# A change to a kernel

A Trainium2 kernel in Tile. Each change is traced through the code before it is run; then its result is given, and at the end why.

## The inputs

From the reference program:

~~~python
D_MODEL = 1024
BATCH = 1
SEQ = 256
DEPTH = 2
HEAD_DIM = 64
A_Q_HEADS = 8
A_KV_HEADS = 2
WINDOW = 128
B_HEADS = 8
WIN_ROWS = 8
WIN_COLS = 16
QCOLS = 16
KCOLS = QCOLS + WIN_COLS
C_Q_HEADS = 8
C_KV_HEADS = 2
A_Q = A_Q_HEADS * HEAD_DIM
A_KV = A_KV_HEADS * HEAD_DIM
B_W = B_HEADS * HEAD_DIM
C_Q = C_Q_HEADS * HEAD_DIM
C_KV = C_KV_HEADS * HEAD_DIM
BRANCH_WIDTH = A_Q
N_BRANCH = 3
IN_SIZES = (A_Q, A_KV, A_KV, B_W, B_W, B_W, C_Q, C_KV, C_KV, N_BRANCH * D_MODEL)
N_IN = A_Q + 2 * A_KV + 3 * B_W + C_Q + 2 * C_KV + N_BRANCH * D_MODEL
D_FF = 2816
META = 16
BLOCK = 128
PAD_FRONT = BLOCK - META
GRID_W = 64
ROPE_THETA = 10000.0
EPS = 1e-6
NEG = -1e30
kernel_name = "hybrid_gated_window_neighbourhood_axial_encoder"
_drawn_inputs = setup_inputs
def setup_inputs(seed: int = 0) -> dict:
    key = jax.random.key(seed)
    ks = jax.random.split(key, 17)
    f32 = jnp.float32
    def nrm(k, shape, scale):
        return jax.random.normal(k, shape, f32) * scale
    def gain(k, shape):
        return 1.0 + 0.02 * jax.random.normal(k, shape, f32)
    return {
        "x": nrm(ks[0], (BATCH, SEQ, D_MODEL), 1.0),
        "meta_tokens": nrm(ks[1], (META, D_MODEL), 1.0),
        "ffn1_norm": gain(ks[2], (DEPTH, D_MODEL)),
        "ffn1_w_in": nrm(ks[3], (DEPTH, D_MODEL, 2 * D_FF), D_MODEL ** -0.5),
        "ffn1_w_out": nrm(ks[4], (DEPTH, D_FF, D_MODEL), D_FF ** -0.5),
        "mix_norm": gain(ks[5], (DEPTH, D_MODEL)),
        "w_in": nrm(ks[6], (DEPTH, D_MODEL, N_IN), D_MODEL ** -0.5),
        "sink_a": nrm(ks[7], (DEPTH, A_Q_HEADS), 0.5),
        "rpb_b": nrm(ks[8], (DEPTH, B_HEADS, 2 * WIN_ROWS - 1, 2 * WIN_COLS - 1), 0.1),
        "qnorm_c": gain(ks[9], (DEPTH, HEAD_DIM)),
        "knorm_c": gain(ks[10], (DEPTH, HEAD_DIM)),
        "w_branch": nrm(ks[11], (DEPTH, N_BRANCH, BRANCH_WIDTH, D_MODEL), BRANCH_WIDTH ** -0.5),
        "w_out": nrm(ks[12], (DEPTH, D_MODEL, D_MODEL), D_MODEL ** -0.5),
        "ffn2_norm": gain(ks[13], (DEPTH, D_MODEL)),
        "ffn2_w_in": nrm(ks[14], (DEPTH, D_MODEL, 2 * D_FF), D_MODEL ** -0.5),
        "ffn2_w_out": nrm(ks[15], (DEPTH, D_FF, D_MODEL), D_FF ** -0.5),
        "final_norm": gain(ks[16], (D_MODEL,)),
    }
def setup_inputs(seed=0):
    import zlib
    import numpy as np
    out = dict(_drawn_inputs(seed))
    spreads = {}
    factors = {'ffn1_norm': 4.481,
     'mix_norm': 8.0,
     'sink_a': 8.0,
     'rpb_b': 4.945,
     'qnorm_c': 8.0,
     'knorm_c': 8.0,
     'ffn2_norm': 4.929,
     'final_norm': 2.86}
    for name, (base, spread) in spreads.items():
        noise = np.random.default_rng([zlib.crc32(name.encode()), seed]).standard_normal(out[name].shape)
        drawn = base * np.exp(spread * noise) if base else spread * noise
        out[name] = __import__('jax').numpy.asarray(drawn.astype(out[name].dtype))
    for name, factor in factors.items():
        out[name] = (out[name] * factor).astype(out[name].dtype)
    return out
~~~

## The kernel

This version passes the check below. Parts that the changes do not touch are left out, as marked.

~~~python
import math
from contextlib import ExitStack
import numpy as np
import concourse.bass as bass
import concourse.tile as tile
from concourse import mybir
from concourse._compat import with_exitstack
F32 = mybir.dt.float32
F32R = mybir.dt.float32r
AF = mybir.ActivationFunctionType
ALU = mybir.AluOpType
AX = mybir.AxisListType.X
PSUM = bass.MemoryType.PSUM
D = 1024
DFF = 2816
DEPTH = 2
META = 16
GRID = 256
T = GRID + META
ROWS, COLS = 4, 64
HD = 64
EPS = 1e-6
NEG = -1e30
A_Q, A_KV = 0, 512
B_Q, B_K, B_V = 768, 1280, 1792
C_Q, C_KV = 2304, 2816
GATES = 3072
def _constants():
    tok = np.arange(T)
    grid = tok < GRID
    col = np.where(grid, tok // ROWS, tok - GRID)
    row = np.where(grid, tok % ROWS, -1)
    pos = np.where(grid, META + row * COLS + col, tok - GRID)
    p = np.arange(128)
    d = p % HD
    def angles(position, freq_index, dim):
        inv = (10000.0 ** (-(np.arange(0, dim, 2) / dim))).astype(np.float32)
        return (position[None, :].astype(np.float32) * inv[freq_index][:, None]).astype(np.float32)
# ... lines 39 to 47 left out
    def window(qpos):
        ok = (np.abs(qpos[:, None] - pos[None, :]) <= 128) | ~grid[None, :]
        return np.where(ok, 0.0, NEG)
    mask_a = [window(pos[i * 128:(i + 1) * 128]) for i in range(2)]
    mask_am = window(np.tile(pos[GRID:], 8))
    mask_b = []
    for i in range(2):
        qc = 32 * i + 31 - p // ROWS
        kc = np.tile(24 * i + np.arange(40), ROWS)
        start = np.clip(qc - 8, 0, COLS - 16)
        ok = (kc[None, :] >= start[:, None]) & (kc[None, :] < start[:, None] + 16)
        mask_b.append(np.concatenate([np.where(ok, 0.0, NEG), np.zeros((128, META))], axis=1))
    head = p // META
    eye = np.eye(128)
# ... lines 62 to 72 left out
def encoder_kernel(ctx: ExitStack, tc: tile.TileContext, x, meta_tokens, ffn1_norm, ffn1_w_in, ffn1_w_out,
# ... lines 74 to 76 left out
    PE, ACT, DVE, POOL = nc.tensor, nc.scalar, nc.vector, nc.gpsimd
    _, where = _constants()
    NCONST = consts.shape[1]
    RAW, SPLIT, PTS = 4, 4, 4
    const = ctx.enter_context(tc.tile_pool(name="const", bufs=1))
    big = ctx.enter_context(tc.tile_pool(name="big", bufs=1))
    wts = ctx.enter_context(tc.tile_pool(name="wts", bufs=2))
    sb = ctx.enter_context(tc.tile_pool(name="sb", bufs=2))
    ps = ctx.enter_context(tc.tile_pool(name="ps", bufs=1, space=PSUM))
    counter = [0]
    def nm(s):
        counter[0] += 1
        return f"{s}{counter[0]}"
    def scr():
        return sb.tile([128, 2, T], F32, name=nm("scr"), tag="scr", bufs=5)
    def acc_tile():
        return ps.tile([128, 2, 512], F32, name=nm("acc"), tag="acc", bufs=2)
    def bank(tag, bufs=1):
        return ps.tile([128, 512], F32, name=nm(tag), tag=tag, bufs=bufs)
    def bc(ap, n):
        return ap[:, None, :].to_broadcast([ap.shape[0], n, ap.shape[1]])
    flip_copy = [0]
    def late_dma(dst, src):
        tc.keep_in_program_order(nc.sync.dma_start(dst, src))
    def evac(dst, src):
        flip_copy[0] ^= 1
        if flip_copy[0]:
            ACT.copy(dst, src)
        else:
            DVE.tensor_copy(dst, src)
    cst = const.tile([128, NCONST], F32, name="cst")
    n_id = where["ident"][1]
    ACT.dma_start(cst[:, :n_id], consts[:, :n_id])
    def C(name):
        a, b = where[name]
        return cst[:, a:b]
    ident, heads = C("ident"), C("heads")
    ones = const.tile([128, 128], F32, name="ones")
    POOL.memset(ones, 1.0)
    cc = const.tile([128, 4], F32, name="cc")
    for i, v in enumerate((1.5, HD * EPS, -1.0)):
        POOL.memset(cc[:, i:i + 1], v)
    h = big.tile([128, 8, T], F32, name="h")
    def wide():
        return sb.tile([128, 4, T], F32, name=nm("p"), tag="p", bufs=3)
    def qk(*shape, dt=F32):
        n = math.prod(shape)
        t = sb.tile([128, 1408], dt, name=nm("qk"), tag="qk", bufs=6)[:, :n]
        names = " ".join("abcd"[:len(shape)])
        return t.rearrange(f"p ({names}) -> p {names}", **dict(zip("abcd", shape)))
    norm1 = sb.tile([128, 128], F32, name="norm1", tag="dg", bufs=2)[:16]
    ACT.dma_start(norm1, ffn1_norm.rearrange("l (k p) -> (l k) p", p=128))
    pt = bank("s", 3)
    for _ in range(10):
        PE.matmul(pt[:, :128], ones, ones, start=True, stop=True)
    m_nat = qk(D)[:META]
    ACT.dma_start(m_nat, meta_tokens)
    x_nat = [wide().rearrange("p k t -> p (k t)")[:, :D] for _ in range(2)]
    for half in range(2):
        for i in range(2):
            nc.sync.dma_start(x_nat[i][:, half * 512:(half + 1) * 512],
                              x[0, i * 128:(i + 1) * 128, half * 512:(half + 1) * 512])
    pt = bank("pv")
    gcol = const.tile([128, 60], F32, name="gcol")
    PE.transpose(pt[:, :16], norm1, ident[:16, :16])
    DVE.tensor_copy(gcol[:, :16], pt[:, :16])
    pt = bank("pv")
    for k in range(8):
        PE.transpose(pt[:, k * META:(k + 1) * META], m_nat[:, k * 128:(k + 1) * 128], ident[:META, :META])
    DVE.tensor_copy(h[:, :, GRID:], pt[:, :8 * META].rearrange("p (k t) -> p k t", k=8))
    def load_pair(j):
        pt = bank("s", 3)
        for i in range(2):
            for k in range(2):
                c0 = (2 * j + k) * 128
                PE.transpose(pt[:, (2 * i + k) * 128:(2 * i + k + 1) * 128], x_nat[i][:, c0:c0 + 128], ident)
        hv = h[:, 2 * j:2 * j + 2, :GRID].rearrange("p k (c r) -> p k c r", r=ROWS)
        pv = pt.rearrange("p (i k r c) -> p k c i r", i=2, k=2, r=2)
        for k in range(2):
            g = gcol[:, 2 * j + k:2 * j + k + 1]
            xv = x32[:, 2 * j + k, :GRID].rearrange("p (c i r) -> p c i r", i=2, r=2)
            if k:
                DVE.tensor_scalar(xv, pv[:, k], g, None, op0=ALU.mult)
            else:
                ACT.activation(xv, pv[:, k], AF.Copy, scale=g)
        for i in range(2):
            (DVE.tensor_copy if i else ACT.copy)(hv[:, :, :, 2 * i:2 * i + 2], pv[:, :, :, i])
    gshuf = const.tile([128, 4], F32, name="gshuf")
    swap16 = [(i + 16) % 32 for i in range(32)]
    sink = const.tile([128, DEPTH, 8], F32, name="sink")
    sinks_tg = const.tile([128, 2, DEPTH * 8], F32, name="sinks_tg")
    def unit(nk, loads, pairs=False, turned=False):
        n = nk * 256
        raw = wts.tile([128, 1024], F32, name=nm("raw"), tag="raw", bufs=RAW)
        hi = wts.tile([128, 1024], F32R, name=nm("hi"), tag="hi", bufs=SPLIT)
        lo = wts.tile([128, 1024], F32R, name=nm("lo"), tag="lo", bufs=SPLIT)
        for dst, src in loads:
            nc.sync.dma_start(dst(raw[:, :n]), src)
        if turned:
            order = "k g t" if pairs else "k t g"
            rv, hv, lv = (t[:, :n].rearrange(f"p ({o} {c}) -> p k t g a b c", k=nk, t=2, g=2, a=2, b=2)
                          for t, o, c in ((raw, order, "b a c"), (hi, "k t g", "a b c"), (lo, "k t g", "a b c")))
            for g in range(2):
                for b in range(2):
                    ts = slice(None) if pairs else 0
                    h_, r_, l_ = hv[:, :, ts, g, :, b], rv[:, :, ts, g, :, b], lv[:, :, ts, g, :, b]
                    ACT.copy(h_, r_)
                    DVE.tensor_tensor(l_, r_, h_.bitcast(F32), op=ALU.subtract)
            if not pairs:
                hv, rv, lv = (t[:, :n].rearrange("p (k c) -> p k c", k=nk)[:, :, 128:] for t in (hi, raw, lo))
                ACT.copy(hv, rv)
                DVE.tensor_tensor(lv, rv, hv.bitcast(F32), op=ALU.subtract)
        elif pairs:
            rv = raw[:, :n].rearrange("p (k g t c) -> p k g t c", g=2, t=2, c=HD)
            hv = hi[:, :n].rearrange("p (k t g c) -> p k t g c", g=2, t=2, c=HD)
            lv = lo[:, :n].rearrange("p (k t g c) -> p k t g c", g=2, t=2, c=HD)
            for g in range(2):
                ACT.copy(hv[:, :, :, g], rv[:, :, g])
                DVE.tensor_tensor(lv[:, :, :, g], rv[:, :, g], hv[:, :, :, g].bitcast(F32), op=ALU.subtract)
        else:
            ACT.copy(hi[:, :n], raw[:, :n])
            DVE.tensor_tensor(lo[:, :n], raw[:, :n], hi[:, :n].bitcast(F32), op=ALU.subtract)
        return (hi[:, :n].rearrange("p (k c) -> p k c", k=nk), lo[:, :n].rearrange("p (k c) -> p k c", k=nk))
    def plain(w, r0, nk, c0, turned=False):
        units = []
        while nk:
            n = min(nk, 4)
            units.append(unit(n, [(lambda t, n=n: t.rearrange("p (k c) -> p k c", k=n),
                                   w[r0:r0 + n * 128, c0:c0 + 256].rearrange("(k p) c -> p k c", p=128))],
                              turned=turned))
            r0 += n * 128
            nk -= n
        return units
    def head_pairs(w, c0, half, turned=False):
        units = []
        for r0 in (0, 512):
            loads = []
            for g in range(2):
                src = w[r0:r0 + 512, c0 + g * 256 + half * 128:c0 + g * 256 + half * 128 + 128]
                loads.append((lambda t, g=g: t.rearrange("p (k g c) -> p k g c", k=4, g=2)[:, :, g, :],
                              src.rearrange("(k p) c -> p k c", p=128)))
            units.append(unit(4, loads, pairs=True, turned=turned))
        return units
    def branch_rows(w, c0, paired):
        if not paired:
            return plain(w, 0, 4, c0)
        src = w[:, c0:c0 + 256].rearrange("(g t p) c -> g p t c", g=2, t=4)
        return [unit(4, [(lambda t, g=g: t[g * HD:(g + 1) * HD].rearrange("p (k c) -> p k c", k=4), src[g])
                         for g in range(2)])]
    def mm(acc, units, xh, xl, xk, n, tiles=(0, 1)):
        rows = [(hi, lo, kk) for hi, lo in units for kk in range(hi.shape[1])]
        for k, (hi, lo, kk) in enumerate(rows):
            if isinstance(xh, list):
                rh, rl = xh[k // 4][:, k % 4, :n], xl[k // 4][:, k % 4, :n]
            else:
                rh, rl = xh[:, xk + k, :n], xl[:, xk + k, :n]
            for m in tiles:
                o = acc[:, m, :n]
                a, b = hi[:, kk, m * 128:(m + 1) * 128], lo[:, kk, m * 128:(m + 1) * 128]
                PE.matmul(o, a, rh, start=k == 0, stop=False)
                PE.matmul(o, a, rl, start=False, stop=False)
                PE.matmul(o, b, rh, start=False, stop=k == len(rows) - 1)
    def residual(mp, units, xh, xl, n, nxt):
        a = acc_tile()
        if isinstance(nxt, Final) and mp == 3:
            for m in range(2):
                mm(a, units, xh, xl, 0, n, (m,))
                hv = h[:, 6 + m, :n]
                DVE.scalar_tensor_tensor(hv, a[:, m, :n], 0.5, hv, op0=ALU.mult, op1=ALU.add)
                nxt.tile(6 + m, n)
            return
        mm(a, units, xh, xl, 0, n)
        hv = h[:, 2 * mp:2 * mp + 2, :n]
        DVE.scalar_tensor_tensor(hv, a[:, :, :n], 0.5, hv, op0=ALU.mult, op1=ALU.add)
        if nxt is not None:
            nxt.pair(mp, n)
    def split(hi, lo, src):
        ACT.copy(hi, src)
        DVE.tensor_tensor(lo, src, hi.bitcast(F32), op=ALU.subtract)
    def rsqrt(dst, v, tmp):
        ACT.activation(dst, v, AF.Sqrt)
        DVE.reciprocal(dst, dst)
        DVE.tensor_tensor(tmp, dst, dst, op=ALU.mult)
        DVE.tensor_tensor(tmp, tmp, v, op=ALU.mult)
        DVE.scalar_tensor_tensor(tmp, tmp, -0.5, cc[:, :1].to_broadcast(list(tmp.shape)), op0=ALU.mult, op1=ALU.add)
        DVE.tensor_tensor(dst, dst, tmp, op=ALU.mult)
    class Norm:
        def __init__(self, g0):
            self.g0 = g0
            self.xh = big.tile([128, 8, T], F32R, name=nm("xh"), tag="xh")
            self.xl = big.tile([128, 8, T], F32R, name=nm("xl"), tag="xl")
            self.ss = big.tile([128, 2, T], F32, name=nm("ss"), tag="ss")
        def pair(self, j, n, whole=None):
            for k in (2 * j + 1, 2 * j) if whole is None else ():
                g = gcol[:, self.g0 + k:self.g0 + k + 1]
                if k % 2:
                    DVE.tensor_scalar(self.xh[:, k, :n], h[:, k, :n], g, None, op0=ALU.mult)
                else:
                    ACT.activation(self.xh[:, k, :n], h[:, k, :n], AF.Copy, scale=g)
                DVE.scalar_tensor_tensor(self.xl[:, k, :n], h[:, k, :n], g, self.xh[:, k, :n].bitcast(F32),
                                         op0=ALU.mult, op1=ALU.subtract)
            if whole is not None:
                k = slice(2 * j, 2 * j + 2)
                ACT.copy(self.xh[:, k, :n], whole[:, k, :n])
                DVE.tensor_tensor(self.xl[:, k, :n], whole[:, k, :n], self.xh[:, k, :n].bitcast(F32), op=ALU.subtract)
            dst = (scr() if j else self.ss)[:, :, :n]
            ACT.activation(dst, h[:, 2 * j:2 * j + 2, :n], AF.Square)
            if j:
                ss = self.ss[:, :, :n]
                DVE.tensor_tensor(ss, ss, dst, op=ALU.add)
        def finish(self, n):
            pt = bank("s", 3)
            DVE.tensor_tensor(self.ss[:, 0, :n], self.ss[:, 0, :n], self.ss[:, 1, :n], op=ALU.add)
            PE.matmul(pt[:, :n], ones, self.ss[:, 0, :n], start=True, stop=True)
            r = big.tile([128, T], F32, name=nm("rstd"), tag="rstd", bufs=1)
            t = scr()
            DVE.tensor_scalar(t[:, 0, :n], pt[:, :n], 1.0 / D, EPS, op0=ALU.mult, op1=ALU.add)
            rsqrt(r[:, :n], t[:, 0, :n], t[:, 1, :n])
            return r
    def other_gains():
        grows = sb.tile([128, 128], F32, name="grows", tag="dg", bufs=2)[:44]
        for i, g in enumerate((mix_norm, ffn2_norm)):
            late_dma(grows[16 * i:16 * i + 16], g.rearrange("l (k p) -> (l k) p", p=128))
        late_dma(grows[32:40], final_norm.rearrange("(k p) -> k p", p=128))
        for i, g in enumerate((qnorm_c, knorm_c)):
            late_dma(grows[40 + 2 * i:42 + 2 * i].rearrange("l (r d) -> l r d", r=2),
                     g[:, None, :].to_broadcast([DEPTH, 2, HD]))
        pt = bank("pv")
        PE.transpose(pt[:, :44], grows, ident[:44, :44])
        DVE.tensor_copy(gcol[:, 16:], pt[:, :44])
        DVE.stream_shuffle(gshuf, gcol[:, 56:60], swap16)
    def ffn(w1, w2, norm, nxt, n, first=None):
        r = rb = None
        for half, (k0, nk) in enumerate(((0, 12), (12, 10))):
            hh = big.tile([128, 12, T], F32R, name=nm("hh"), tag="hh")
            hl = big.tile([128, 12, T], F32R, name=nm("hl"), tag="hl")
            for j in range(nk // 2):
                if r is None and first is not None:
                    ga = first
                else:
                    ga = acc_tile()
                    mm(ga, plain(w1, 0, 8, (k0 + 2 * j) * 128), norm.xh, norm.xl, 0, n)
                if r is None:
                    r = norm.finish(n)
                    rb = bc(r[:, :n], 2)
                ua = acc_tile()
                mm(ua, plain(w1, 0, 8, DFF + (k0 + 2 * j) * 128), norm.xh, norm.xl, 0, n)
                g = scr()[:, :, :n]
                gate, up = ga[:, :, :n], ua[:, :, :n]
                if half == 0 and j == 0:
                    u = scr()[:, :, :n]
                    ACT.copy(g, gate)
                    ACT.copy(u, up)
                    gate, up = g, u
                DVE.tensor_tensor(g, gate, rb, op=ALU.mult)
                ACT.activation(g, g, AF.Silu)
                DVE.tensor_tensor(g, g, rb, op=ALU.mult)
                DVE.tensor_tensor(g, up, g, op=ALU.mult)
                split(hh[:, 2 * j:2 * j + 2, :n], hl[:, 2 * j:2 * j + 2, :n], g)
            if first is not None and not half:
                other_gains()
            for mp in range(4):
                residual(mp, plain(w2, k0 * 128, nk, mp * 256), hh, hl, n, nxt if half else None)
    def small(shape=(128, 8)):
        return sb.tile(list(shape), F32, name=nm("sm"), tag="sm", bufs=14)
    def scores(p, i, s, den, mx, add, start, scale):
        n = s.shape[1]
        if scale is None:
            DVE.tensor_tensor_reduce(p[:, i, :n], s, add, -0.125, start, op0=ALU.add, op1=ALU.min,
                                     accum_out=mx[:, i:i + 1])
            ACT.activation(p[:, i, :n], p[:, i, :n], AF.Exp, bias=mx[:, i:i + 1], scale=-1.0,
                           accum_out=den[:, i:i + 1])
        else:
            DVE.tensor_reduce(mx[:, i:i + 1], s, axis=AX, op=ALU.max)
            DVE.scalar_tensor_tensor(mx[:, i:i + 1], mx[:, i:i + 1], scale, cc[:, 2:3], op0=ALU.mult, op1=ALU.mult)
            ACT.activation(p[:, i, :n], s, AF.Exp, bias=mx[:, i:i + 1], scale=scale, accum_out=den[:, i:i + 1])
    def add_sinks(den, mx, sinks, n):
        e = small()
        DVE.tensor_tensor(e[:, :n], sinks, mx[:, :n], op=ALU.add)
        ACT.activation(e[:, :n], e[:, :n], AF.Exp)
        DVE.tensor_tensor(den[:, :n], den[:, :n], e[:, :n], op=ALU.add)
    def normalise(p, den):
        n = p.shape[1]
        DVE.reciprocal(den[:, :n], den[:, :n])
        DVE.tensor_tensor(p, p, den[:, :n, None].to_broadcast([128, n, p.shape[2]]), op=ALU.mult)
    def backwards(ap, blocks):
        return bass.AP(tensor=ap.tensor, offset=ap.offset + 127, ap=[list(ap.ap[0]), [128, blocks], [-1, 128]])
    def weighted(pv, vm, pmt, both, of_tile):
        for t in range(4 if vm is not None else 0):
            PE.matmul(pv[:, t * 128:(t + 1) * 128], vm[:, t * 128:(t + 1) * 128], pmt, start=t == 0, stop=False)
        for t, pts in enumerate(both):
            for kt in range(2):
                for g in range(2):
                    a, b = of_tile(t, g, kt, pts)
                    PE.matmul(pv[g * HD:(g + 1) * HD, t * 128:(t + 1) * 128], a, b,
                              start=vm is None and kt == 0, stop=kt == 1 and (vm is None or t == 3))
    def spread_meta(dst, src):
        DVE.tensor_tensor(dst, src, C("head_of")[:, :, None].to_broadcast([128, 8, HD]), op=ALU.mult)
    def stack_q(qs, src):
        n = src.shape[2]
        for g in range(2):
            own, other = slice(g * HD, (g + 1) * HD), slice((1 - g) * HD, (2 - g) * HD)
            dst = qs[:, g, :, :n]
            ACT.copy(dst[own], src[own])
            DVE.tensor_tensor(dst[other], src[own], dst[own].bitcast(F32), op=ALU.subtract)
    def stack_k(src):
        ks = qk(4, T, dt=F32R)
        for g in range(2):
            own, other = slice(g * HD, (g + 1) * HD), slice((1 - g) * HD, (2 - g) * HD)
            for rows in (own, other):
                ACT.copy(ks[rows, g, :], src[own])
            for rows in (own, other):
                DVE.tensor_tensor(ks[rows, 2 + g, :], src[own], ks[own, g, :].bitcast(F32), op=ALU.subtract)
        return ks
    def v_prep(vt, meta_queries):
        vrep = sb.tile([128, 8, META], F32, name=nm("vrep"), tag="vrep", bufs=1)
        ACT.copy(vrep, vt[:, None, GRID:].to_broadcast([128, 8, META]))
        pt = bank("s", 3)
        for i in range(2):
            PE.transpose(pt[:, i * 128:(i + 1) * 128], vt[:, i * 128:(i + 1) * 128], ident)
        PE.transpose(pt[:, 256:384], vrep.rearrange("p a b -> p (a b)"), ident)
        v01 = sb.tile([128, 2, 128], F32, name=nm("v01"), tag="v01", bufs=2)
        DVE.tensor_copy(v01, pt[:, :256].rearrange("p (a b) -> p a b", a=2))
        vm = sb.tile([128, 8, HD], F32, name=nm("vm"), tag="vm", bufs=2)
        vv = pt[:, 256:384].rearrange("p (g d) -> p g d", g=2)
        for t in range(4):
            DVE.tensor_tensor(vm[:, 2 * t:2 * t + 2, :], vv,
                              C("head_of")[:, 2 * t:2 * t + 2, None].to_broadcast([128, 2, HD]), op=ALU.mult)
        v16 = None
        if meta_queries:
            PE.transpose(pt[:META, 384:512], vt[:, GRID:], ident)
            v16 = sb.tile([META, 128], F32, name=nm("v16"), tag="v16", bufs=1)
            DVE.tensor_copy(v16, pt[:META, 384:512])
        return v01, vm.rearrange("p h d -> p (h d)"), v16
    def grouped(br, q, kk, vt, oh, ol, masks, mask_m, sinks, sink_m, rq, meta_queries):
        v01, vm, v16 = v_prep(vt, meta_queries)
        if rq is None:
            sinks, nsink = sinks
        def products(qi, half, pm):
            p, mx, den = wide(), small(), small()
            for i in range(4):
                t, g = 2 * half + i // 2, i % 2
                s = bank("s", 3)[:, :T]
                for part in range(2):
                    PE.matmul(s, q[half][:, g, i // 2, qi * 128:(qi + 1) * 128], kk[:, 2 * part + g, :],
                              start=part == 0, stop=part == 1)
                if rq is None:
                    scores(p, i, s, den, mx, masks[qi], nsink[:, 2 * t + g:2 * t + g + 1], None)
                else:
                    c = qi * 8 + 2 * t + g
                    scores(p, i, s, den, mx, None, None, rq[:, c:c + 1])
            if rq is None:
                add_sinks(den, mx, sinks[:, 4 * half:4 * half + 4], 4)
            normalise(p[:, :, :GRID], den)
            DVE.tensor_tensor(pm[:, 4 * half:4 * half + 4], p[:, :, GRID:],
                              den[:, :4, None].to_broadcast([128, 4, META]), op=ALU.mult)
            return p
        def turned(p):
            both = []
            for t2 in range(2):
                pt = bank("s", 3)
                for g in range(2):
                    for kt in range(2):
                        PE.transpose(pt[:, (2 * g + kt) * 128:(2 * g + kt + 1) * 128],
                                     p[:, 2 * t2 + g, kt * 128:(kt + 1) * 128], ident)
                pts = sb.tile([128, 512], F32, name=nm("pts"), tag="pts", bufs=PTS)
                ACT.copy(pts, pt)
                both.append(pts)
            return both
        def values(qi, pm, both):
            pmt = sb.tile([128, 128], F32, name=nm("pmt"), tag="pmt", bufs=2)
            pt = bank("s", 3)
            PE.transpose(pt[:, :128], pm.rearrange("p a b -> p (a b)"), ident)
            DVE.tensor_copy(pmt, pt[:, :128])
            pv = bank("pv")
            weighted(pv, vm, pmt, both, lambda t, g, kt, pts: (
                v01[:, kt, g * HD:(g + 1) * HD], pts[:, (2 * g + kt) * 128:(2 * g + kt + 1) * 128]))
            sl = (slice(None), slice(4 * br, 4 * br + 4), slice(qi * 128, (qi + 1) * 128))
            split(oh[sl], ol[sl], pv.rearrange("p (t q) -> p t q", t=4))
        def meta_products():
            qm = sb.tile([128, 2, 2, HD], F32R, name=nm("qm"), tag="qm", bufs=1)
            POOL.memset(qm.bitcast(F32), 0.0)
            for g in range(2):
                for half in range(2):
                    ACT.copy(qm[:, g, g, half * 32:half * 32 + 32].rearrange("p (t j) -> p t j", t=2),
                             q[half][:, g, :, GRID:])
            s = bank("s", 3)[:, :T]
            for g in range(2):
# ... lines 465 to 467 left out
            p = sb.tile([128, 1, T], F32, name=nm("pq"), tag="pq", bufs=1)
            den, mx = small(), small()
            nsm = None
            if rq is None:
                nsm = small()[:, :1]
                DVE.tensor_tensor(nsm, sink_m, cc[:, 2:3], op=ALU.mult)
            scores(p, 0, s, den, mx, mask_m, nsm, None if rq is None else rq[:, 16:17])
            if rq is None:
                add_sinks(den, mx, sink_m, 1)
            normalise(p[:, 0:1, :], den)
            return p
        last = None
        for qi in range(2):
            pm = sb.tile([128, 8, META], F32, name=nm("pm"), tag="pm", bufs=2)
            done = []
            for half in range(2):
                p = products(qi, half, pm)
                if last is not None:
                    last()
                yield
# ... lines 488 to 491 left out
        last()
        if not meta_queries:
            return
        yield
        pt = bank("s", 3)
        for kt in range(2):
            PE.transpose(pt[:, kt * 128:(kt + 1) * 128], p[:, 0, kt * 128:(kt + 1) * 128], ident)
        PE.transpose(pt[:META, 256:384], p[:, 0, GRID:], ident)
        pts = sb.tile([128, 512], F32, name=nm("pts"), tag="pts", bufs=PTS)
        evac(pts[:, :256], pt[:, :256])
        evac(pts[:META, 256:384], pt[:META, 256:384])
        yield
        pv = bank("pv")
        for g in range(2):
            o = pv[g * HD:(g + 1) * HD, :HD]
# ... lines 507 to 513 left out
    KB, KH = 176, 88
    def bias_load(l, qi):
        raw = qk(8, KB)
        POOL.memset(raw[:, :, 160:], 0.0)
        for a in range(4):
            for kr in range(4):
                off = l * 8 * 465 + (kr + a + 4) * 31 - (16 if qi == 0 else 24)
                src = bass.AP(tensor=rpb_b.tensor, offset=rpb_b.offset + off, ap=[[1, 32], [465, 8], [1, 40]])
                nc.sync.dma_start(raw[a::4, :, kr * 40:(kr + 1) * 40], src)
        DVE.scalar_tensor_tensor(raw, raw, 8.0, bc(C(f"mask_b{qi}"), 8), op0=ALU.mult, op1=ALU.add)
        return raw
    def neighbourhood(biases, q, kb, vb, oh, ol, meta_queries):
        vk = []
        for qi in range(2):
            for kt in range(2):
# ... lines 529 to 531 left out
                a = sb.tile([128, 2 * T], F32, name=nm("vk"), tag="vk", bufs=4)[:KH, :512]
                evac(a, pt[:KH, :])
                vk.append(a)
        if meta_queries:
            vrep = sb.tile([128, 4, 8, META], F32, name=nm("vrb"), tag="pts", bufs=PTS)
# ... lines 537 to 540 left out
            vm = sb.tile([128, 8, HD], F32, name=nm("vm"), tag="vm", bufs=2)
# ... lines 542 to 544 left out
            pm = sb.tile([128, 8, META], F32, name=nm("pm"), tag="pm", bufs=2)[:META]
# ... lines 546 to 560 left out
            pmt = sb.tile([128, 128], F32, name=nm("pmt"), tag="pmt", bufs=2)
# ... lines 562 to 568 left out
        def products(qi, half):
            p, mx, den = wide(), small(), small()
            for i in range(4):
                t, g = 2 * half + i // 2, i % 2
                s = bank("s", 3)[:, :KB]
                PE.matmul(s, q[g * HD:(g + 1) * HD, t, qi * 128:(qi + 1) * 128],
                          kb[g * HD:(g + 1) * HD, t, qi, :], start=True, stop=True)
                scores(p, i, s, den, mx, biases[qi][:, 2 * t + g, :], 3.0e38, None)
            normalise(p[:, :, :KB], den)
            return p
        def turned(p):
            both = []
            for t2 in range(2):
                pt = bank("s", 3)
                for g in range(2):
                    for kt in range(2):
                        PE.transpose(pt[:KH, (2 * g + kt) * 128:(2 * g + kt + 1) * 128],
                                     p[:, 2 * t2 + g, kt * KH:(kt + 1) * KH], ident)
                pts = sb.tile([128, 512], F32, name=nm("pts"), tag="pts", bufs=PTS)
                ACT.copy(pts[:KH].rearrange("p (b q) -> p b q", b=4), backwards(pt[:KH], 4))
                both.append(pts)
            return both
        def values(qi, both):
            pv = bank("pv")
            weighted(pv, None, None, both, lambda t, g, kt, pts: (
                vk[2 * qi + kt][:, (2 * t + g) * HD:(2 * t + g + 1) * HD],
                pts[:KH, (2 * g + kt) * 128:(2 * g + kt + 1) * 128]))
            sl = (slice(None), slice(4, 8), slice(qi * 128, (qi + 1) * 128))
            split(oh[sl], ol[sl], pv.rearrange("p (t q) -> p t q", t=4))
        last = None
        for qi in range(2):
# ... lines 600 to 608 left out
    def mixer(l, norm, nxt, last):
# ... lines 610 to 620 left out
        xh, xl = norm.xh, norm.xl
        oh = big.tile([128, 12, T], F32R, name=nm("oh"), tag="hh")
        ol = big.tile([128, 12, T], F32R, name=nm("ol"), tag="hl")
        def proj(wt, n=T):
            a = acc_tile()
            mm(a, wt, xh, xl, 0, n)
            return a
        def q_tile():
            return qk(4, T)
        def kv_tile(tag):
            return sb.tile([128, T], F32, name=nm(tag), tag=tag, bufs=2)
        kb = qk(4, 2, KB)
        def kept(half):
            a = scr()
            ACT.copy(a, proj(plain(w, 0, 8, B_V + half * 256))[:, :, :T])
            return a
# ... lines 637 to 639 left out
        for dst, c0 in ((vb, B_V), (kb, B_K)):
# ... lines 641 to 655 left out
        def rope_a(dst, src, m):
            n = src.shape[2]
            t = scr()[:, :m, :n]
            DVE.stream_shuffle(t, src, swap16)
            DVE.tensor_tensor(t, t, bc(tab[:, 1, :n], m), op=ALU.mult)
            DVE.tensor_tensor(dst, src, bc(tab[:, 0, :n], m), op=ALU.mult)
            DVE.tensor_tensor(dst, dst, t, op=ALU.add)
        va = kv_tile("v")
        ka, kc, qa, qc = [], [], [], []
        def a_keys():
            nonlocal tab
            tab = sb.tile([128, 2, T], F32, name=nm("tab"), tag="tab", bufs=1)
            DVE.tensor_tensor(tab[:, 0, :], C("cos_a"), r, op=ALU.mult)
            DVE.tensor_tensor(tab[:, 1, :], C("sin_a"), r, op=ALU.mult)
            a = proj(plain(w, 0, 8, A_KV, turned=True))
            kf = scr()
            rope_a(kf[:, 0:1, :], a[:, 0:1, :T], 1)
            DVE.tensor_tensor(va, a[:, 1, :T], r, op=ALU.mult)
            ka.append(stack_k(kf[:, 0, :]))
        def a_queries(half):
            a = proj(head_pairs(w, A_Q, half, turned=True), n_out)
            qf = scr()[:, :, :n_out]
            rope_a(qf, a[:, :, :n_out], 2)
            qa.append(qk(2, 2, T, dt=F32R))
            stack_q(qa[half], qf)
        def mix_a():
            sink_m = None
            if not last:
                t8 = small()
                DVE.tensor_tensor(t8, sink[:, l, :], C("head_of"), op=ALU.mult)
                sink_m = sb.tile([128, 8], F32, name=nm("sinkm"), tag="sinkm", bufs=1)[:, :1]
                DVE.tensor_reduce(sink_m, t8, axis=AX, op=ALU.add)
            return grouped(0, qa, ka[0], va, oh, ol, (C("mask_a0"), C("mask_a1")), C("mask_am"),
                           [sinks_tg[:, i, 8 * l:8 * l + 8] for i in range(2)],
                           sink_m, None, not last)
        rq, rqv, t24 = (sb.tile([128, 24], F32, name=nm(x), tag=x, bufs=1) for x in ("rq", "rqv", "t24"))
        tbq = []
        sqm = sb.tile([128, 4, META], F32, name=nm("sqm"), tag="sqm", bufs=1)
        vc = kv_tile("v")
        def rope_c(dst, u, col, m, tb):
            n = u.shape[2]
            t = scr()[:, :m, :n]
            if not tb:
                tb.append(sb.tile([128, 2, T], F32, name=nm("tab"), tag="tab", bufs=1) if m == 2 else scr())
                ACT.activation(tb[0][:, 0, :], C("cos_c"), AF.Copy, scale=gcol[:, 56 + col:57 + col])
                ACT.activation(tb[0][:, 1, :], C("sin_c"), AF.Copy, scale=gshuf[:, col:col + 1])
            tb = tb[0]
            DVE.stream_shuffle(t, u, swap16)
            DVE.tensor_tensor(dst, u, bc(tb[:, 0, :n], m), op=ALU.mult)
            DVE.tensor_tensor(t, t, bc(tb[:, 1, :n], m), op=ALU.mult)
            DVE.tensor_tensor(dst, dst, t, op=ALU.add)
        def c_keys():
# ... lines 708 to 721 left out
            DVE.tensor_tensor(kf[:, 0, :], kf[:, 0, :], rk[:, 0, :], op=ALU.mult)
            kc.append(stack_k(kf[:, 0, :]))
        def c_queries(half):
            a = proj(head_pairs(w, C_Q, half), n_out)
            u, sq = scr()[:, :, :n_out], scr()[:, :, :n_out]
            DVE.tensor_tensor(u, a[:, :, :n_out], rb[:, :, :n_out], op=ALU.mult)
            ACT.activation(sq, u, AF.Square)
# ... lines 729 to 733 left out
            DVE.tensor_copy(rqv[:, :16].rearrange("p (q h c) -> p q h c", q=2, h=2)[:, :, half, :],
                            a[:, 0, T:T + 8].rearrange("p (q c) -> p q c", q=2))
            if not last:
                ACT.copy(sqm[:, 2 * half:2 * half + 2, :], sq[:, :, GRID:])
                if half:
                    for g in range(2):
                        rows = slice(g * HD, (g + 1) * HD)
                        PE.matmul(a[rows, 1, T:T + 1], sqm[rows].rearrange("p t j -> p (t j)"), ones[rows, :1],
                                  start=True, stop=True)
                    DVE.tensor_copy(rqv[:, 16:17], a[:, 1, T:T + 1])
            qf = scr()[:, :, :n_out]
            rope_c(qf, u, l, 2, tbq)
            qc.append(qk(2, 2, T, dt=F32R))
            stack_q(qc[half], qf)
            if half:
                nq = 16 if last else 17
                DVE.tensor_tensor(rqv[:, :nq], rqv[:, :nq], cc[:, 1:2].to_broadcast([128, nq]), op=ALU.add)
                rsqrt(rq[:, :nq], rqv[:, :nq], t24[:, :nq])
        def mix_c():
            return grouped(2, qc, kc[0], vc, oh, ol, None, None, None, None, rq, not last)
        c_keys()
        qb = q_tile()
        for half in range(2):
            a = proj(plain(w, 0, 8, B_Q + half * 256), n_out)
            for qi in range(2):
                o = qb[:, 2 * half:2 * half + 2, qi * 128:(qi + 1) * 128]
                back = bass.AP(tensor=o.tensor, offset=o.offset + 127, ap=[list(o.ap[0]), list(o.ap[1]), [-1, 128]])
                DVE.tensor_tensor(back, a[:, :, qi * 128:(qi + 1) * 128], bc(r[:, qi * 128:(qi + 1) * 128], 2),
                                  op=ALU.mult)
            if not last:
                DVE.tensor_tensor(qb[:, 2 * half:2 * half + 2, GRID:], a[:, :, GRID:T], bc(r[:, GRID:], 2),
                                  op=ALU.mult)
        tot, halves = [], []
        gates = {}
        def gate(b, mp):
            g = gates[b, mp] = sb.tile([128, 2, T], F32, name=nm("gate"), tag="gate", bufs=2)[:, :, :n_out]
            a = proj(plain(w, 0, 8, GATES + b * D + mp * 256), n_out)
            DVE.tensor_tensor(g, a[:, :, :n_out], rb[:, :, :n_out], op=ALU.mult)
            ACT.activation(g, g, AF.Tanh, scale=0.5)
        def branch(b, mp):
            if b == 1:
                tot.append(sb.tile([128, 2 * T], F32, name=nm("tot"), tag="vk", bufs=4).rearrange(
                    "p (m t) -> p m t", m=2))
            if b == 2 and not halves:
                halves.extend([qk(4, T, dt=F32R) for _ in range(2)] for _ in range(2))
            g = gates.pop((b, mp))
            a = acc_tile()
            mm(a, branch_rows(w_branch[l, b], mp * 256, b != 1), oh, ol, 4 * b, n_out)
            i, j = divmod(2 * mp, 4)
            tt = tot[mp][:, :, :n_out]
# ... lines 784 to 786 left out
            elif b == 2:
                DVE.tensor_tensor(tt, tt, g, op=ALU.add)
                split(halves[0][i][:, j:j + 2, :n_out], halves[1][i][:, j:j + 2, :n_out], tt)
        def weave(attention, plan):
            plan = list(plan)
            for _ in attention:
                for work, *which in (plan.pop(0) if plan else ()):
                    work(*which)
            for pieces in plan:
                for work, *which in pieces:
                    work(*which)
        weave(neighbourhood(biases, qb, kb, vb, oh, ol, not last),
              [[(a_keys,)], [(a_queries, 0)], [(gate, 1, 0)], [(a_queries, 1)], [(gate, 1, 1)]])
        weave(mix_a(),
# ... lines 801 to 803 left out
        for mp in range(4):
            if mp > 1:
                gate(2, mp)
            branch(2, mp)
        mh, ml = halves
        for mp in range(4):
            residual(mp, plain(w_out[l], 0, 8, mp * 256), mh, ml, n_out, nxt)
    class Final:
        def __init__(self):
            self.ss = big.tile([128, 2, T], F32, name=nm("ss"), tag="ss")
            self.y = [wide().rearrange("p k t -> p (k t)")[:, :D] for _ in range(2)]
        def gained(self, k, n):
            ACT.activation(h[:, k, :n], h[:, k, :n], AF.Copy, scale=gcol[:, 48 + k:49 + k])
        def pair(self, j, n):
            sq = scr() if j else self.ss
            ACT.activation(sq[:, :, :n], h[:, 2 * j:2 * j + 2, :n], AF.Square)
            if j:
                POOL.tensor_tensor(self.ss[:, :, :n], self.ss[:, :, :n], sq[:, :, :n], op=ALU.add)
            for k in (2 * j, 2 * j + 1):
                self.gained(k, n)
            if j == 1:
                for qi in range(2):
                    pt = bank("s", 3)
                    self.turn(pt, qi, range(4))
                    evac(self.y[qi][:, :512], pt)
        def turn(self, pt, qi, tiles):
            for k in tiles:
                PE.transpose(pt[:, k % 4 * 128:(k % 4 + 1) * 128], h[:, k, qi * 128:(qi + 1) * 128], ident)
        def tile(self, k, n):
            if k == 6:
                self.sq = scr()
            ACT.activation(self.sq[:, k - 6, :n], h[:, k, :n], AF.Square)
            if k == 6:
                v = small()
                ACT.activation(v[:, :1], self.sq[:, 0, :1], AF.Sqrt)
                self.pt = [bank("s", 3) for _ in range(2)]
                self.st = [bank("s", 3), bank("pv")]
            parts = [self.ss[:, 0], self.ss[:, 1], self.sq[:, 0]] if k == 6 else [self.sq[:, 1]]
            for qi in range(2):
                for i, part in enumerate(parts):
                    PE.matmul(self.st[qi][:, :1], part[:, qi * 128:(qi + 1) * 128], ones[:, :1],
                              start=k == 6 and i == 0, stop=k == 7)
            self.gained(k, n)
            for qi in range(2):
                self.turn(self.pt[qi], qi, (4, 5, 6) if k == 6 else (7,))
        def finish(self):
            dst = out[0].rearrange("(r q c) d -> q c r d", r=ROWS, q=2)
            v, r, t = small(), small(), small()
            for qi in range(2):
                DVE.tensor_scalar(v[:, qi:qi + 1], self.st[qi][:, :1], 1.0 / D, EPS, op0=ALU.mult, op1=ALU.add)
            rsqrt(r[:, :2], v[:, :2], t[:, :2])
            for qi in range(2):
                rc = r[:, qi:qi + 1]
                DVE.tensor_scalar(self.y[qi][:, :512], self.y[qi][:, :512], rc, None, op0=ALU.mult)
                ACT.activation(self.y[qi][:, 512:], self.pt[qi], AF.Copy, scale=rc)
                (nc.sync if qi == 0 else ACT).dma_start(dst[qi], self.y[qi])
    norm = Norm(0)
    x32 = big.tile([128, 12, T], F32, name="x32", tag="hh")
    DVE.tensor_tensor(x32[:, :8, GRID:], h[:, :, GRID:], gcol[:, :8, None].to_broadcast([128, 8, META]), op=ALU.mult)
    first = acc_tile()
    raws = []
    for i in range(2):
        raw = wts.tile([128, 1024], F32, name=nm("raw"), tag="raw", bufs=RAW)
        nc.sync.dma_start(raw.rearrange("p (k c) -> p k c", k=4),
                          ffn1_w_in[0][i * 512:(i + 1) * 512, :256].rearrange("(k p) c -> p k c", p=128))
        raws.append(raw)
    for j in range(4):
        load_pair(j)
        for k in (2 * j, 2 * j + 1):
            for m in range(2):
                c0 = (k % 4) * 256 + m * 128
                PE.matmul(first[:, m, :T], raws[k // 4][:, c0:c0 + 128], x32[:, k, :], start=k == 0, stop=k == 7)
    for j in range(4):
        norm.pair(j, T, x32)
    for l in range(DEPTH):
        last = l == DEPTH - 1
        nxt = Norm(16 + 8 * l)
        ffn(ffn1_w_in[l], ffn1_w_out[l], norm, nxt, T, first if l == 0 else None)
        norm, nxt = nxt, Norm(32 + 8 * l)
        mixer(l, norm, nxt, last)
        norm, nxt = nxt, (Final() if last else Norm(8))
        ffn(ffn2_w_in[l], ffn2_w_out[l], norm, nxt, GRID if last else T)
        norm = nxt
    norm.finish()
_INS = ['x', 'meta_tokens', 'ffn1_norm', 'ffn1_w_in', 'ffn1_w_out', 'mix_norm', 'w_in', 'sink_a', 'rpb_b',
        'qnorm_c', 'knorm_c', 'w_branch', 'w_out', 'ffn2_norm', 'ffn2_w_in', 'ffn2_w_out', 'final_norm']
_OUTS = [((1, 256, 1024), 'float32')]
def kernel(**inputs):
    import concourse.bacc as _bacc
    from concourse.bass_utils import run_bass_kernel_spmd as _run
    nc = _bacc.Bacc("TRN2", target_bir_lowering=False, num_devices=1)
    given = {name: np.ascontiguousarray(inputs[name]) for name in _INS}
    given['consts'] = _constants()[0]
    arrays, args = {}, []
    for name, a in given.items():
        arrays[f"in_{name}_dram"] = a
        args.append(nc.dram_tensor(f"in_{name}_dram", a.shape, mybir.dt.from_np(a.dtype), kind="ExternalInput").ap())
    for i, (shape, dtype) in enumerate(_OUTS):
        dt = mybir.dt.from_np(np.dtype(dtype))
        args.append(nc.dram_tensor(f"out_{i}_dram", shape, dt, kind="ExternalOutput").ap())
# ... lines 904 to 909 left out
~~~

## The check

Each version is built for the chip and then run in the instruction-level simulator with its race detector on. The run must end, and the outputs must be finite and agree with the reference within bounds. A version can fail by a data race, a semaphore race, a deadlock, NaN or inf, wrong values, a read of memory that it has not written, or a refusal by the build. The simulator fills memory that was never written with NaN and refuses most reads of bytes that still belong to an earlier tile. Tile gives a tile its slot at its first write; tiles of one tag take their slots in the order in which the code first writes them, while other ready work may be reordered; a deadlock over slots is found when the kernel is built.

## Change 1, to the kernel above

~~~diff
--- before.py
+++ after.py
@@ -363,7 +363,8 @@
         return bass.AP(tensor=ap.tensor, offset=ap.offset + 127, ap=[list(ap.ap[0]), [128, blocks], [-1, 128]])
     def weighted(pv, vm, pmt, both, of_tile):
         for t in range(4 if vm is not None else 0):
-            PE.matmul(pv[:, t * 128:(t + 1) * 128], vm[:, t * 128:(t + 1) * 128], pmt, start=t == 0, stop=False)
+            r = slice(2 * t * META, 2 * (t + 1) * META)
+            PE.matmul(pv[:, t * 128:(t + 1) * 128], vm[r, t * 128:(t + 1) * 128], pmt[r], start=t == 0, stop=False)
         for t, pts in enumerate(both):
             for kt in range(2):
                 for g in range(2):
~~~

### Trace

1. The diff has one hunk, in `weighted`. It adds `r = slice(2 * t * META, 2 * (t + 1) * META)` and narrows both operands of the first matmul loop to `vm[r, t * 128:(t + 1) * 128]` and `pmt[r]`. Output `pv`, its `start`/`stop` flags, the pool tags and the tiles are unaltered. It touches SBUF tags `vm` and `pmt` and the PSUM tag `pv` (one bank).

2. Shapes. META is 16, so `r` is 0:32 for t=0, 32:64 for t=1, 64:96 for t=2 and 96:128 for t=3. The stationary operand becomes [32,128], the moving operand [32,128], and the output stays [128,128] at columns 128t. Both operands start at the same partition, one of 0/32/64/96, which the Trainium skill's TensorE page names as the row positions. Both are F32 in SBUF. The contraction sizes agree at 32, so these rules give no refusal.

3. Are products lost by dropping 96 rows? `v_prep` builds `vrep` as [128, 8, META], flattened to column a*16+b; after the transpose, row a*16+b holds meta token b. Then `vm[:, 2t:2t+2, :]` is `vv` times `head_of[:, 2t:2t+2]`. The head index is `head = p // META`; the line filling `head_of` is left out. If it is the indicator that the name and its use in `spread_meta` suggest, columns of heads 2t and 2t+1 are nonzero only on rows 32t..32t+31. For t=0 that is rows 0..31, for t=2 rows 64..95, for t=3 rows 96..127.

4. Does `pmt` carry the matching rows? `pm[:, 4 * half:4 * half + 4]` is filled with i = 0..3, where head is 2t+g = 4*half+i. The transpose of "p (a b)" puts head a, meta b at row 16a+b. So `pmt[32t:32t+32]` holds heads 2t and 2t+1. Dropped terms were multiplications by zero under that indicator; the sums agree.

5. Are the bytes written? `vm` is written over all 128 partitions by four DVE instructions, and `pmt` wholly by `DVE.tensor_copy(pmt, pt[:, :128])`. The reads are subsets of what was read before, so no unwritten byte is reached. `neighbourhood`'s printed `values` passes `None` for `vm`, so its loop runs zero trips.

6. Accumulation bits. t=0 has `start=True`, clears the bank on all four quadrants and sets columns 0..127. For t=1..3 the bits are clear, so those columns are overwritten and set. The `of_tile` matmuls then have `start=False` because `vm` is not None, and add. The output still spans all 128 partitions, so the clear still covers every quadrant; this closes.

7. Can two of the four matmuls now run at once? Before, each used all 128 array rows, so each shared its rows with its neighbour. Now t=0 occupies row group 0, t=1 group 32, t=2 group 64, t=3 group 96. The TensorE page says weights for a different `row_grp` are pulled ahead of matmuls in flight and that row-tiled matmuls run concurrently, starting about 4 ns apart. Starts and ends stay in program order, but the spans overlap.

8. Where do they write? `pv = bank("pv")` is [128, 512] F32, 2048 bytes per partition, exactly one bank. t=0 writes bytes 0..511, t=1 512..1023, t=2 1024..1535, t=3 1536..2047: one bank, all four quadrants each. Disjoint columns do not help, since the PSUM page states that two TensorE writes from different row tiles of one tiling mode into one bank × quadrant raise PSUM_COLLISION, measured at 4 or more fp32 columns. Each trip here writes 128.

9. Does anything order them? All four are on the PE queue, with no instruction between and no read of `pv` until `split`. For two TensorE instructions Tile gives queue order only, and its P10 entry excepts exactly two TensorE writes from different row tiles into one bank, asking for a PSUM tile per row tile. All four trips share one `pv`. The pair t=0, t=1 therefore conflicts first.

10. Other places with row tiles: `neighbourhood.products` uses rows g*64 but each score goes to its own `s` bank. The `of_tile` matmuls after the loop contract 128 rows in `grouped`, sharing row group 96 with t=3, so they cannot run beside it. `c_queries` writes different column quadrants for its two row groups. None has the new loop's pattern of one bank and the same quadrants.

11. Values, flags and shapes hold. The fault is the four row-tiled writes into one bank, met at the first `values` call of `mix_a` in layer 0. Forecast: a PSUM bank conflict; the remaining doubt is whether the simulator's detector tracks row tiles, in which case finite correct values would pass.

Verdict before the run: it fails with a data race (chance of passing: 30 in 100).

### Result

The version failed with a data race.

~~~text
PsumBankConflict: PSUM bank conflict (core 0): PE WRITE(pv536_3873) and the earlier PE WRITE(pv536_3873) both use PSUM bank 3, partitions 0-31, and nothing orders them: the earlier instruction is PE instruction #2502 and engine PE is only synchronized with PE instructions through #2490. PSUM collision: two Tensor Engine matmuls from different row tiles (stationary operands at SBUF partitions 0 and 32, tiling mode 32x128) write the same PSUM bank quadrant (partitions 0-127 and 0-127) without ordering. The PE array runs different row tiles of one tiling mode concurrently; on trn2 this is NRT error 1004 (PSUM_COLLISION) at 4 or more fp32 columns per matmul and silently wrong sums at 1-2 columns.
Prior Instruction I-3874 :  PE Matmult wait:S[DVE_49]>=383 out=[dt.float32@pv536_3873_set:[[512, 128], [1, 128]]] in=[dt.float32@pmt534_3869_set:[[128, 32], [1, 128]], dt.float32@vm467_3520_set:[[512, 32], [1, 128]]] start_tensor_calc=True stop_tensor_calc=False tile_size=(32, 128) tile_position=(0, 0) 
Current Instruction I-3875 :  PE Matmult out=[dt.float32@pv536_3873_set+128:[[512, 128], [1, 128]]] in=[dt.float32@pmt534_3869_set+4096:[[128, 32], [1, 128]], dt.float32@vm467_3520_set+16512:[[512, 32], [1, 128]]] start_tensor_calc=False stop_tensor_calc=False tile_size=(32, 128) tile_position=(32, 0) 
~~~

## Trying a fix

Steps 7 to 9 found this fault. PE instructions I-3874 and I-3875 are the trips t=0 and t=1: tile positions (0, 0) and (32, 0), mode 32x128, both into `pv536_3873`, bank 3. The start `2 * t * META` set it off; a repair must keep every trip on row group 0.

~~~diff
--- before.py
+++ after.py
@@ -364,5 +364,5 @@
     def weighted(pv, vm, pmt, both, of_tile):
         for t in range(4 if vm is not None else 0):
-            r = slice(2 * t * META, 2 * (t + 1) * META)
+            r = slice(0, 2 * (t + 1) * META)
             PE.matmul(pv[:, t * 128:(t + 1) * 128], vm[r, t * 128:(t + 1) * 128], pmt[r], start=t == 0, stop=False)
         for t, pts in enumerate(both):
~~~

All four trips start at partition 0 and contract 32, 64, 96 and 128 rows, so they share row group 0 and queue order suffices. Rows past a trip's two heads stay dropped; the earlier rows multiply `vm` zeros if the left-out `head_of` is the likely indicator. No tile, bank or count changes. The remaining risk is that the detector treats the different tiling modes of the trips as unordered, which seems unlikely because their rows overlap. Chance of passing: 90 in 100.

The patched version passed the check.

The pass confirms that trips starting at partition 0 clear the conflict; the patched version was not run on a chip. The patch cures the fault: all trips share array rows. It gives up the four-way overlap and part of the narrowing: trips 1 and 2 contract 64 and 96 rows, trip 3 all 128. "a repair must keep every trip on row group 0" is too strong: a separate PSUM tile per row tile would also keep the writes apart. That repair was not tried, and the printed tags `acc`, `s` and `pv` already take all eight banks. The forecast's zeros rest on the left-out `head_of`.

## Why change 1 failed

The rule that decides the case is on the Trainium skill's PSUM page: different row tiles of one tiling mode may not write one bank × quadrant at the same time, and disjoint columns do not help. Before the change, each trip read `vm` and `pmt` over all 128 partitions, so neighbouring trips shared every array row and could not overlap.

The hazard is real on trn2; this kernel was not run on a chip.

The trace in hindsight. Steps 7 to 9 decided it.

Step 11 is false in "whether the simulator's detector tracks row tiles, in which case finite correct values would pass": tracking row tiles is what makes the version fail; only a detector blind to them could pass it.

Step 10's "None has the new loop's pattern" goes beyond the print, since parts of `meta_products` and `neighbourhood` are left out. Step 3 rests on the unprinted filling of `head_of`, as it says. Step 11's "first `values` call of `mix_a` in layer 0" is likely, but the message does not name the call.

The first run settles that the detector tracks row tiles. The patched version's pass supports dropping the rows past each trip's two heads. It does not test dropping the rows before them, since the patched trips still read those.

To carry over. When a change narrows a matmul's contraction to partition slices at 0/32/64/96, check whether matmuls that nothing orders beyond the queue now sit on different row tiles of one tiling mode and write the same PSUM bank and a common quadrant; disjoint columns and queue order do not separate them.
